# A change to a kernel

A Trainium2 kernel in raw Bass. Each change is traced through the code before it is run; then its result is given, and at the end why.

## The inputs

From the reference program:

~~~python
D_MODEL = 2048
BATCH = 1
SEQ = 256
DEPTH = 1
Q_BLOCK = 128
ROPE_THETA = 10000.0
NORM_EPS = 1e-6
MLA_HEADS = 8
MLA_NOPE_DIM = 128
MLA_ROPE_DIM = 64
MLA_V_DIM = 128
MLA_Q_LORA = 512
MLA_KV_LORA = 256
MLA_OUT = MLA_HEADS * MLA_V_DIM
DIFF_HEADS = 4
DIFF_HEAD_DIM = 128
DIFF_V_DIM = 2 * DIFF_HEAD_DIM
DIFF_W = DIFF_HEADS * 2 * DIFF_HEAD_DIM
DIFF_OUT = DIFF_HEADS * DIFF_V_DIM
MIX_WIDTH = MLA_OUT + DIFF_OUT
IN_SPLITS = (MLA_Q_LORA, MLA_KV_LORA, MLA_ROPE_DIM, DIFF_W, DIFF_W, DIFF_W)
IN_WIDTH = sum(IN_SPLITS)
MEM_TOKENS = 256
X_HEADS = 4
X_HEAD_DIM = 128
X_WIDTH = X_HEADS * X_HEAD_DIM
FFN_HIDDEN = int(math.ceil(8 * D_MODEL / 3 / 256) * 256)
PLE_DIM = 256
HEAD_DIM = 128
ATTN_HEADS = 8
RET_HEADS = 8
ATTN_WIDTH = ATTN_HEADS * HEAD_DIM
RET_WIDTH = RET_HEADS * HEAD_DIM
MIX_WIDTH_2 = ATTN_WIDTH + RET_WIDTH
IN_COLS = 3 * ATTN_WIDTH + 4 * RET_WIDTH
D_FF = -(-(8 * D_MODEL) // (3 * 256)) * 256
MOBA_BLOCK = 256
MOBA_TOPK = 3
MOBA_Q_CHUNK = 32
def setup_inputs(seed=0):
    out = dict(first_inputs(seed))
    for name, value in second_inputs(seed + 1).items():
        if name != "x":
            out[name + "_2"] = value
    return out
def setup_inputs(seed=0):
    import zlib
    import numpy as np
    out = dict(_drawn_inputs(seed))
    spreads = {}
    factors = {'g_q_lat': 8.0,
     'g_kv_lat': 8.0,
     'g_diff_sub': 3.783,
     'g_xattn': 8.0,
     'g_mem': 8.0,
     'g_ffn': 3.384,
     'q_norm_2': 8.0,
     'k_norm_2': 8.0,
     'g_ret_2': 2.997,
     'g_ple_2': 22.25,
     'b_ple_gate_2': 200.0}
    for name, (base, spread) in spreads.items():
        noise = np.random.default_rng([zlib.crc32(name.encode()), seed]).standard_normal(out[name].shape)
        drawn = base * np.exp(spread * noise) if base else spread * noise
        out[name] = __import__('jax').numpy.asarray(drawn.astype(out[name].dtype))
    for name, factor in factors.items():
        out[name] = (out[name] * factor).astype(out[name].dtype)
    return out
~~~

## The kernel

This version passes the check below. Parts that the changes do not touch are left out, as marked.

~~~python
from contextlib import ExitStack, contextmanager
import numpy as np
import concourse.bass as bass
from concourse import mybir
F32 = mybir.dt.float32
F32R = mybir.dt.float32r
I32 = mybir.dt.int32
ALU = mybir.AluOpType
ACT = mybir.ActivationFunctionType
AX = mybir.AxisListType
P = 128
T = 256
TT = T // P
D = 2048
KC = D // P
CB = 4
NB = CB * P
UK = 2
UE = UK * NB
RING = 4
MLA_H, NOPE, ROPE, Q_LAT, KV_LAT = 8, 128, 64, 512, 256
DIFF_H = 4
X_H = 4
A_H = R_H = 8
HID = 5632
PLE = 256
GROUPS = (4, 4, 3)
assert sum(GROUPS) * NB == HID and max(GROUPS) * CB <= KC
LAMBDA_INIT = 0.8 - 0.6 * 1.0
EPS = 1e-6
EPS_DIFF = 1e-5
NEG = -1e30
BCOLS = CB * T
VECTORS = (("g_mix", KC), ("g_q_lat", Q_LAT // P), ("g_kv_lat", KV_LAT // P), ("g_xattn", KC), ("g_mem", KC),
# ... lines 35 to 37 left out
VCOL = {}
for _name, _n in VECTORS:
    VCOL[_name] = sum(n for m, n in VECTORS[:len(VCOL)])
VN = sum(n for _, n in VECTORS)
VCOL["g_both"] = VN
THETA = 10000.0
ROUNDER = 1.5 * 2.0 ** 23
TWO_PI_1 = 6.28125
TWO_PI_2 = round((2 * np.pi - TWO_PI_1) * 2 ** 20) / 2 ** 20
TWO_PI_PARTS = (TWO_PI_1, TWO_PI_2, float(2 * np.pi - TWO_PI_1 - TWO_PI_2))
PI_IN = 3.1415925
C_IDENT, C_MASK, C_FREQ, C_N = 0, P, 2 * P, 2 * P + 4
U_IN = (Q_LAT + 512 + 3 * 1024) // NB * (KC // UK)
U_UQ = 3 * (Q_LAT // P // UK)
U_UKV = 4 * (KV_LAT // P // UK)
U_X = KC // UK
U_RES = D // NB * (KC // UK)
U_XO = D // NB * (CB // UK)
U_MLP = 2 * sum(GROUPS) * (KC // UK) + sum(D // NB * g * CB // UK for g in GROUPS)
U_IN2 = 14 * (KC // UK)
U_PLE = D // NB * (PLE // P // UK)
UNITS = U_IN + U_UQ + U_UKV + 2 * U_X + U_RES + U_X + U_XO + U_MLP + U_IN2 + U_RES + U_MLP + U_PLE + U_RES
AT_MEM = U_IN + U_UQ + U_UKV + RING
AT_DECAY = AT_MEM - RING + 2 * U_X + U_RES + U_X + U_XO + U_MLP + U_IN2 + RING
AT_P = AT_DECAY
N_MEM, N_DECAY, N_P = D * T // P // UE, R_H // 2, 1
RAWS = UNITS + N_MEM + N_DECAY + N_P
class Tally:
    def __init__(self):
        self.fixed, self.per, self.turn = 0, 0, None
    def add(self, n=1):
        self.fixed += n
        return self.value()
    def value(self, back=0):
        if self.turn is None:
            return self.fixed - back
        return self.turn * self.per + (self.fixed - back)
@contextmanager
def turns(engine, n, counts):
    start = {tally: tally.fixed for tally in counts}
    with engine.Fori(0, n) as turn:
        for tally, per in counts.items():
            tally.turn, tally.per = turn, per
        yield turn
    for tally, per in counts.items():
        assert tally.fixed - start[tally] == per, (tally.fixed - start[tally], per)
        tally.fixed += (n - 1) * per
        tally.turn = None
FIRST_JOBS = [("diff", h) for h in range(DIFF_H)] + [("mla", h) for h in range(MLA_H)]
CROSS_JOBS = [("cross", h) for h in range(X_H)]
SECOND_JOBS = [("ret", h) for h in range(R_H)] + [("moba", h) for h in range(A_H)]
JOBS = FIRST_JOBS + CROSS_JOBS + SECOND_JOBS
SCALE = {"mla": (NOPE + ROPE) ** -0.5, "diff": P ** -0.5, "cross": P ** -0.5, "moba": P ** -0.5}
def slot_of(n):
    return (n + (n < len(FIRST_JOBS))) % 2
def nth(n, kinds):
    return sum(kind in kinds for kind, _ in JOBS[:n + 1])
SOFT = ("diff", "mla", "cross", "moba")
KEPT = ("diff", "ret")
SPLIT = ("mla", "cross", "moba")
def outputs_at(n0, n_jobs, step):
    return [n for n in range(n0, n0 + n_jobs) if n - n0 + (1 if JOBS[n][0] == "ret" else 3) == step]
def two_blocks(nc: bass.Bass, stream, x_in, vectors, consts, tables, positions, out):
    with ExitStack() as ctx:
        def sb(name, shape, dt=F32):
            return ctx.enter_context(nc.sbuf_tensor(name, shape, dt))
        def sem(name):
            return ctx.enter_context(nc.semaphore(name))
# ... lines 106 to 113 left out
        heads = sb("heads", [P, 14 * BCOLS])
# ... lines 115 to 129 left out
        acc = ctx.enter_context(nc.psum_tensor("acc", [P, 2, BCOLS], F32))
        pt = ctx.enter_context(nc.psum_tensor("pt", [P, 2, 2 * T], F32))
        po = ctx.enter_context(nc.psum_tensor("po", [P, 2, 2 * T], F32))
# ... lines 133 to 150 left out
        hi_ready = sem("hi_ready")
# ... lines 152 to 163 left out
        head_done = sem("head_done")
        kept_ready = sem("kept_ready")
        head_split = sem("head_split")
# ... lines 167 to 170 left out
        def chunks(t, first, n=CB):
            return t[:, first * T:(first + n) * T]
        def block_of(t, b):
            return t[:, bass.ds(b * BCOLS, BCOLS)]
        def by_chunk(ap):
            return ap.rearrange("p (c t) -> p c t", c=CB)
        def over_chunks(row):
            return row.rearrange("p (o t) -> p o t", o=1).broadcast_to([P, CB, T])
        def gain(name, c):
            return vec[:, bass.ds(c + VCOL[name], 1)]
# ... lines 181 to 186 left out
        DQ, DK, DV, QN, QR, KN, MV, KR = 0, 8, 16, 24, 32, 36, 44, 52
        XK, XV, XQ = 0, 4, 8
        AQ, AK, AV, RQ, RK, RV, RG = 0, 8, 16, 24, 32, 40, 48
        PP = 0
        NU = KC // UK
        NBD = D // NB
        ROTATED_FIRST, ROTATED_SECOND = 6, 8 + 2
# ... lines 194 to 196 left out
            def load(r, slot):
                sp.dma_start(raw[:, slot, :], stream[bass.ds(r, 1)].rearrange("o p n -> (o p) n"))\
                    .then_inc(raw_landed[slot], 16)
            def load_x(b):
                sp.dma_start(block_of(x, b), block_of(x_in, b)).then_inc(x_landed[b], 16)
# ... lines 202 to 219 left out
        def _(pool):
            pool.dma_start(con[:, :], consts).then_inc(con_landed, 16)
            pool.dma_start(tmp_b[:, 0:T].bitcast(I32), positions.rearrange("(o t) -> o t", o=1).broadcast_to([P, T]))\
                .then_inc(con_landed, 16)
            pool.wait_ge(heads_ready, ROTATED_FIRST)
            pool.dma_start(tab[:, :], tables).then_inc(tab_landed, 16)
        @block.tensor
        def _(pe):
# ... lines 228 to 230 left out
            def unit_split():
                u = units.fixed - 1
                extra = (u >= AT_MEM) * N_MEM + (u >= AT_DECAY) * N_DECAY + (u >= AT_P) * N_P
                return units.value() + extra
# ... lines 235 to 271 left out
            def released(n):
                if n >= 0:
                    kind = JOBS[n][0]
                    if kind in KEPT:
                        pe.wait_ge(kept_ready, nth(n, KEPT))
                    else:
                        pe.wait_ge(head_split, nth(n, SPLIT))
            def means_read():
                if means.fixed:
                    pe.wait_ge(ms_ready, means.fixed)
# ... lines 282 to 297 left out
            def added_sums(both=False, src=tmp_c, n=NBD):
                return lambda: token_sums(src, 1, (sums_ready, seen.add(n + 1)), both=both)
            def tile_sums(n, both=False):
                return lambda: token_sums(tmp_c, n, (tile_squares, tiles.add()), both=both)
            def transposed_read():
                means_read()
                if job[0]:
                    pe.wait_ge(probsT_ready, nth(transposed[0], SOFT))
            def head_sums(src, per=1):
                pe.wait_ge(tile_squares, tiles.add())
                transposed_read()
                for h in range(4):
                    for t in range(TT):
                        for c in range(per):
                            at = (h * per + c) * T + t * P
                            last = pe.matmul(pt[:, 0, h * TT + t:h * TT + t + 1], src[:, at:at + P], ones[:, 0:1],
                                             start=h == 0 and t == 0 and c == 0, stop=c == per - 1,
                                             skip_group_check=True)
                last.then_inc(sums_done, 1)
                means.add()
            def spread():
                pe.wait_ge(inverse_ready, spreads.add())
                transposed_read()
                for h in range(4):
                    for t in range(TT):
                        at = h % 2 * T + t * P
                        last = pe.matmul(pt[:, h // 2, at:at + P],
                                         r_head[:, h * TT + t:h * TT + t + 1].broadcast_to([P, P]), ident,
                                         start=h % 2 == 0 and t == 0, stop=True, skip_group_check=True)
                last.then_inc(sums_done, 1)
                means.add()
            transposed = [-1]
            def operand_need(base):
                return lambda ki: (operand_ready, base + ki * UK // CB + 1)
            def residual(n_units, act, need=None, mid=None, peel=False):
                if mid or peel:
                    one_block(n_units, act, need=need, mid=mid)
                    one_block(n_units, act)
                with turns(pe, NBD // 2 - bool(mid or peel), {units: 2 * n_units, blocks: 2}):
                    for _ in range(2):
                        one_block(n_units, act, need=None if mid or peel else need)
# ... lines 339 to 352 left out
            def scores(n):
# ... lines 354 to 368 left out
                for comp in range(2 if kind == "diff" else 1):
                    parts = {"diff": [(DQ + 2 * h + comp, DK + 2 * h + comp)],
                             "mla": [(QN + h, KN + h), (QR + h // 2, KR + h % 2)],
                             "cross": [(XQ + h, XK + h)], "moba": [(AQ + h, AK + h)]}[kind]
# ... lines 373 to 416 left out
            def first_scores():
                assert slot_of(job[0]) == blocks.fixed % 2
                pe.wait_ge(block_taken, blocks.fixed - 1)
                pe.wait_ge(heads_ready, rotated.fixed)
                scores(job[0])
            def attend(n_jobs, at=None, after=None, started=False):
                n0 = job[0]
                pe.wait_ge(block_taken, blocks.fixed)
                for i in range(n_jobs + 3):
                    if started <= i < n_jobs:
                        scores(n0 + i)
                    if at and i in at:
                        at[i]()
                    if 2 <= i < n_jobs + 2:
                        transposes(n0 + i - 2)
                    for n in outputs_at(n0, n_jobs, i):
                        values(n)
                    if after and i in after:
                        after[i]()
# ... lines 436 to 452 left out
            def memory_keys(part, mid=None):
                if part[0] == 0:
                    pe.wait_ge(exp_ready, len(FIRST_JOBS))
                one_block(NU, norm, need=lambda ki: (raw_read, AT_MEM + ki * UK // CB + 1), mid=mid, part=part)
# ... lines 457 to 473 left out
            def both_sums():
                token_sums(tmp_c, 1, (sums_ready, seen.add(2 * NBD + 2)), both=True)
                token_sums(tmp_b, 1, bank=1, both=True)
# ... lines 477 to 489 left out
            def embedding():
                pe.wait_ge(exp_ready, nth(len(JOBS), SOFT))
                one_block(1, norm, need=lambda ki: (raw_read, AT_P + N_MEM + N_DECAY + N_P))
# ... lines 493 to 507 left out
        def _(act):
            raws, units, taken, rows, means, nmaxs = (Tally() for _ in range(6))
            job = [0]
            def take_raw():
                raws.add()
                at = raws.fixed - 1
                turn = at // RING + 1
                if raws.turn is not None:
                    turn = raws.turn * (raws.per // RING) + turn
                act.wait_ge(raw_landed[at % RING], turn * 16)
                return raw[:, at % RING, :]
            def split(n):
                for _ in range(n):
                    if units.turn is None and units.fixed == UNITS:
                        return
                    src = take_raw()
                    units.add()
                    if units.fixed > RING:
                        act.wait_ge(w_used, units.value(RING))
                    act.activation(w_hi[:, (units.fixed - 1) % RING, :], src, ACT.Copy).then_inc(w_hi_ready, 1)
            def roots(r):
                act.wait_ge(ms_ready, means.add())
                act.activation(r, r, ACT.Sqrt).then_inc(root_ready, 1)
            def split_with_root(r):
                split(NU - 2)
                roots(r)
                split(2)
            def wait_taken(n=1):
                act.wait_ge(block_taken, taken.add(n))
            def wait_rows():
                act.wait_ge(rows_ready, rows.add())
            def hi_gained(src, dst, b, name, n=CB):
                for c in range(n):
                    last = act.activation(dst[:, bass.ds(b * BCOLS + c * T, T)], src[:, c * T:(c + 1) * T], ACT.Copy,
                                          scale=gain(name, b * CB + c))
                last.then_inc(hi_ready, 1)
            def squares(src):
                act.activation(tmp_a[:, :], src, ACT.Square).then_inc(squares_ready, 1)
            def swap(half):
                for a in range(0, P, 2 * half):
                    act.activation(tmp_b[a:a + half, :], tmp_a[a + half:a + 2 * half, :], ACT.Copy)
                    last = act.activation(tmp_b[a + half:a + 2 * half, :], tmp_a[a:a + half, :], ACT.Copy)
                last.then_inc(swap_ready, 1)
            def residual_block(b, name):
                wait_taken()
                squares(block_of(x, b))
                hi_gained(block_of(x, b), norm_hi, b, name)
            def residual(n_units, name, peel=0):
                for b in range(peel):
                    split(n_units)
                    residual_block(b, name)
                with turns(act, (NBD - peel) // 2, {units: 2 * n_units, raws: 2 * n_units, taken: 2}) as i:
                    for j in range(2):
                        split(n_units)
                        residual_block(i * 2 + (j + peel), name)
            def mlp(last_gain):
                def pair(i, first=False):
                    if first:
                        split_with_root(r_main[:, 0:T])
                    else:
                        split(NU)
                    wait_taken()
                    act.activation(tmp_b[:, :], tmp_a[:, :], ACT.Sigmoid).then_inc(func_ready, 1)
                    split(NU)
                    taken.add()
                    wait_rows()
                    act.activation(block_of(mix_hi, i), tmp_b[:, :], ACT.Copy).then_inc(hi_ready, 1)
                for g, n in enumerate(GROUPS):
                    nd = n * CB // UK
                    first = int(g == 0)
                    if first:
                        pair(0, True)
                    with turns(act, n - first, {units: 2 * NU, raws: 2 * NU, taken: 2, rows: 1}) as i:
                        pair(i + first)
                    if g < len(GROUPS) - 1:
                        with turns(act, NBD // 2, {units: 2 * nd, raws: 2 * nd, taken: 2}):
                            split(2 * nd)
                            taken.add(2)
                    elif last_gain:
                        residual(nd, last_gain)
                    else:
                        for b in range(NBD):
                            split(nd)
                            wait_taken()
                            squares(block_of(x, b))
                            for c in range(CB):
                                last = act.activation(chunks(tmp_d, c, 1), chunks(x, b * CB + c, 1), ACT.Square,
                                                      scale=gain("g_final", b * CB + c))
                            last.then_inc(squares_ready, 1)
                            hi_gained(block_of(x, b), norm_hi, b, "g_both")
            def exps(n):
                kind, h = JOBS[n]
                if kind == "ret":
                    return
                if n >= 3 and JOBS[n - 3][0] in SOFT:
                    act.wait_ge(trans_done, nth(n - 3, SOFT))
                act.wait_ge(nmax_ready, nth(n, SOFT))
                prob = probs[n % 3]
                for i in range(2 * TT if kind == "diff" else TT):
                    width = (i + 1) * P if kind == "moba" else T
                    last = act.activation(prob[:, i * T:i * T + width], acc[:, slot_of(n), i * T:i * T + width], ACT.Exp,
                                          bias=nmax[:, n % 3, i:i + 1], scale=SCALE[kind],
                                          accum_out=rowsum[:, n % 3, i:i + 1])
                last.then_inc(exp_ready, 1)
            def copy_transposed(n):
                kind, h = JOBS[n]
                if kind == "ret":
                    return
                act.wait_ge(trans_done, nth(n, SOFT))
                if n >= 2:
                    act.wait_ge(head_done, n - 1)
                dst = tmp_c[:, n % 2 * 2 * T:(n % 2 + 1) * 2 * T]
                if kind == "moba":
                    act.activation(dst[:, 0:T], pt[:, n % 2, 0:T], ACT.Copy)
                    last = act.activation(dst[:, T + P:], pt[:, n % 2, T + P:], ACT.Copy)
                else:
                    last = act.activation(dst, pt[:, n % 2, :], ACT.Copy)
                last.then_inc(probsT_ready, 1)
            def keep(n):
                kind, h = JOBS[n]
                act.wait_ge(head_done, n + 1)
                if kind == "diff":
                    act.activation(chunks(heads, DQ + 2 * h, 2), po[:, n % 2, :], ACT.Copy).then_inc(kept_ready, 1)
                elif kind == "ret":
                    act.activation(chunks(heads, RQ + h, 1), po[:, n % 2, 0:T], ACT.Copy).then_inc(kept_ready, 1)
                else:
                    act.activation(chunks(mix_hi, h, 1), po[:, n % 2, 0:T], ACT.Copy).then_inc(hi_ready, 1)
            def attend(n_jobs, at=None, started=False):
                n0 = job[0]
                for i in range(n_jobs + 3):
                    if 2 <= i < n_jobs + 2:
                        copy_transposed(n0 + i - 2)
                    if started <= i < n_jobs:
                        exps(n0 + i)
                    for n in outputs_at(n0, n_jobs, i):
                        keep(n)
                    if at and i in at:
                        at[i]()
                job[0] += n_jobs
            def head_squares(src, dst, kept):
                act.wait_ge(kept_ready, kept)
                act.activation(dst, src, ACT.Square).then_inc(tile_squares, 1)
            def wait_scaled():
                act.wait_ge(ms_ready, means.add())
            def head_hi(first, src, wait=wait_scaled):
                wait()
                act.activation(chunks(mix_hi, first, src.shape[1] // T), src, ACT.Copy).then_inc(kept_hi_ready, 1)
            act.wait_ge(vec_landed, 16)
            def start_hi(b):
                act.wait_ge(x_landed[b], 16)
                hi_gained(block_of(x, b), norm_hi, b, "g_mix")
            def start_squares(b):
                if b:
                    act.wait_ge(sums_ready, b)
                squares(block_of(x, b))
            for b in range(2):
                start_hi(b)
                split(2)
            for b in range(NBD):
                if b < 2:
                    start_hi(b + 2)
                start_squares(b)
                split(1)
            wait_rows()
            act.activation(lam[:, 2:4], lam[:, 2:4], ACT.Exp).then_inc(func_ready, 1)
            split(2)
            roots(r_main[:, :])
            split(2)
            wait_taken()
            act.activation(tmp_c[:, :], tmp_a[:, :], ACT.Square).then_inc(tile_squares, 1)
            hi_gained(tmp_a, mix_hi, 0, "g_q_lat")
            split(4)
            wait_rows()
            act.activation(tab[:, :], tab[:, :], ACT.Sin).then_inc(func_ready, 1)
            split(2)
            roots(r_aux[:, 0:T])
            split(2)
            wait_taken()
            act.activation(tmp_c[:, 0:2 * T], tmp_a[:, 0:2 * T], ACT.Square).then_inc(tile_squares, 1)
            for c in range(KV_LAT // P):
                last = act.activation(chunks(mix_hi, CB + c, 1), chunks(tmp_a, c, 1), ACT.Copy,
                                      scale=gain("g_kv_lat", c))
            last.then_inc(hi_ready, 1)
            split_with_root(r_kv[:, :])
            wait_taken()
            swap(P // 2)
            for _ in range(3):
                split(NU)
                wait_taken()
                swap(P // 2)
            split(4 + 4)
            taken.add(6)
            split(2)
            wait_taken()
            swap(ROPE // 2)
            split(NU)
            taken.add(2)
            split(4)
            exps(0)
            split(4)
            def memory(m):
                hi_gained(take_raw(), norm_hi, m, "g_mem")
            attend(len(FIRST_JOBS), {
                6: lambda: head_squares(chunks(heads, DQ, 8), chunks(heads, DK, 8), DIFF_H),
                7: lambda: roots(r_head[:, :]),
                10: lambda: head_hi(8, chunks(heads, DQ, 8)),
                9: lambda: memory(0), 11: lambda: memory(1), 12: lambda: memory(2), 13: lambda: memory(3)},
                   started=True)
            split_with_root(r_aux[:, :])
            taken.add(2)
            split(NU)
            residual(NU, "g_xattn")
            split_with_root(r_main[:, 0:T])
            taken.add()
            attend(len(CROSS_JOBS))
            residual(CB // UK, "g_ffn")
            mlp(None)
            split(4)
            roots(r_aux[:, :])
            split(2)
            means.add()
            wait_rows()
            act.activation(r_main[:, :], r_main[:, :], ACT.Sqrt).then_inc(root_ready, 1)
            split(2)
            for b in range(4):
                wait_taken()
                act.activation(tmp_b[:, :], tmp_a[:, :], ACT.Square).then_inc(tile_squares, 1)
                split(2)
                roots(r_head[:, :])
                split(2)
                wait_scaled()
                swap(P // 2)
                split(4)
            taken.add(2)
            split(NU)
            with turns(act, 4, {units: NU, raws: NU, taken: 1}):
                split(NU)
                wait_taken()
                swap(P // 2)
            for b in range(2):
                split(NU)
                wait_taken()
                act.activation(tmp_b[:, :], tmp_a[:, :], ACT.Sigmoid).then_inc(func_ready, 1)
            split(2 * NU)
            taken.add(2 + NBD)
            def embedding():
                src = take_raw()
                act.activation(norm_hi[:, 0:2 * T], src[:, 0:2 * T], ACT.Copy).then_inc(hi_ready, 1)
            raws.add(N_DECAY)
            ret_kept = DIFF_H + 4
            attend(len(SECOND_JOBS), {
                4: lambda: head_squares(chunks(heads, RQ), chunks(heads, RK), ret_kept),
                5: lambda: roots(r_head[:, :]),
                8: lambda: (means.add(), head_hi(8, chunks(heads, RQ), wait_rows),
                            head_squares(chunks(heads, RQ + 4), chunks(heads, RK + 4), ret_kept + 4)),
                9: lambda: roots(r_head[:, :]),
                12: lambda: (means.add(), head_hi(12, chunks(heads, RQ + 4), wait_rows)),
                13: embedding, 17: lambda: split(1), 18: lambda: split(1)}, started=True)
            split(2)
            residual(NU, "g_ffn_2")
            mlp("g_ple_2")
            for b in range(NBD):
                if b == 0:
                    split_with_root(r_main[:, 0:T])
                else:
                    split(NU)
                wait_taken()
                for c in range(CB):
                    last = act.activation(chunks(tmp_b, c, 1), chunks(tmp_a, c, 1), ACT.Sigmoid,
                                          bias=gain("b_ple_gate_2", b * CB + c))
                last.then_inc(func_ready, 1)
            assert units.fixed == UNITS and raws.fixed == RAWS
        @block.vector
        def _(dve):
            (raws, units, ends, taken, his, squared, added, sums, roots_n, swaps, funcs, rows, own,
             kept_his, means) = (Tally() for _ in range(15))
            job = [0]
            def link(ins):
                ins.then_inc(dve_done, 1)
                dve.wait_ge(dve_done, own.add())
            def next_raw():
                raws.add()
                return raw[:, (raws.fixed - 1) % RING, :]
            def split(n):
                for _ in range(n):
                    if units.turn is None and units.fixed == UNITS:
                        return
                    src = next_raw()
                    dve.wait_ge(w_hi_ready, units.add())
                    s = (units.fixed - 1) % RING
                    dve.tensor_tensor(w_lo[:, s, :], src, w_hi[:, s, :].bitcast(F32), ALU.subtract)\
                        .then_inc(raw_read, 1)
            def block_end(n_units):
                dve.wait_ge(w_used, ends.add(n_units))
                taken.add()
                return acc[:, (taken.fixed - 1) % 2, :]
            def took(ins):
                ins.then_inc(block_taken, 1)
                dve.wait_ge(block_taken, taken.value())
            def take_scaled(n_units, dst, r):
                src = block_end(n_units)
                took(dve.tensor_tensor(by_chunk(dst), by_chunk(src), over_chunks(r[:, 0:T]), ALU.mult))
            def take_token_major(n_units, first, width, b, r):
                src = block_end(n_units)
                for t in range(TT):
                    at = first * T + t * width + b * NB
                    last = dve.tensor_scalar(heads[:, at:at + NB], src[:, t * NB:(t + 1) * NB],
                                             r[:, T + t:T + t + 1], None, ALU.mult)
                took(last)
            def take_added(n_units, b):
                src = block_end(n_units)
                took(dve.tensor_tensor(block_of(x, b), block_of(x, b), src, ALU.add))
            def root_ready_of(r):
                dve.wait_ge(root_ready, roots_n.add())
                link(dve.reciprocal(r, r))
            def mean_squares(r, src, count, eps):
                dve.wait_ge(sums_done, sums.add())
                dve.tensor_scalar(r, src, 1.0 / count, eps, ALU.mult, ALU.add).then_inc(ms_ready, 1)
                means.add()
            def head_mean_squares(count, eps):
                mean_squares(r_head[:, :], pt[:, 0, 0:4 * TT], count, eps)
            def head_inverses(factor=None):
                dve.wait_ge(root_ready, roots_n.add())
                ins = dve.reciprocal(r_head[:, :], r_head[:, :])
                if factor is not None:
                    link(ins)
                    ins = dve.tensor_scalar(r_head[:, :], r_head[:, :], factor, None, ALU.mult)
                ins.then_inc(inverse_ready, 1)
            def scaled(ins):
                ins.then_inc(ms_ready, 1)
                dve.wait_ge(ms_ready, means.add())
            def token_norm(r, count, both=False):
                w = T + TT if both else T
                mean_squares(r[:, 0:w], po[:, 0, 0:w], count, EPS)
                root_ready_of(r[:, 0:w])
            def split_with_norm(r, count, both=False, late=0):
                split(NU - 2)
                token_norm(r, count, both)
                split(2 - late)
            def add_squares(src=tmp_a, dst=tmp_c):
                dve.wait_ge(squares_ready, squared.add())
                if added.fixed:
                    dve.wait_ge(sums_ready, added.value())
                dve.tensor_tensor(dst[:, :], dst[:, :], src[:, :], ALU.add).then_inc(sums_ready, 1)
                added.add()
            def fold_squares(sums):
                dve.wait_ge(sums_ready, added.value())
                link(dve.tensor_tensor(chunks(sums, 0, 2), chunks(sums, 0, 2), chunks(sums, 2, 2), ALU.add))
                dve.tensor_tensor(chunks(sums, 0, 1), chunks(sums, 0, 1), chunks(sums, 1, 1), ALU.add)\
                    .then_inc(sums_ready, 1)
                added.add()
            def low(dst, src, hi, done=operand_ready):
                dve.wait_ge(hi_ready, his.add())
                dve.tensor_tensor(dst, src, hi.bitcast(F32), ALU.subtract).then_inc(done, 1)
            def low_gained(src, dst, b, name, n=CB, first=0, done=operand_ready):
                dve.wait_ge(hi_ready, his.add())
                dst_hi, dst_lo = dst
                for c in range(n):
                    at = bass.ds(b * BCOLS + (first + c) * T, T)
                    last = dve.scalar_tensor_tensor(out=dst_lo[:, at], in0=src[:, c * T:(c + 1) * T],
                                                    scalar=gain(name, b * CB + c), in1=dst_hi[:, at].bitcast(F32),
                                                    op0=ALU.mult, op1=ALU.subtract)
                last.then_inc(done, 1)
            def rotate(dst, cos, sin):
                dve.tensor_tensor(by_chunk(dst), by_chunk(tmp_a[:, :]), over_chunks(cos), ALU.mult)
                dve.wait_ge(swap_ready, swaps.add())
                link(dve.tensor_tensor(by_chunk(tmp_b[:, :]), by_chunk(tmp_b[:, :]), over_chunks(sin), ALU.mult))
                dve.tensor_tensor(dst, dst, tmp_b[:, :], ALU.add).then_inc(heads_ready, 1)
            def clear_sums(*which):
                for t in which:
                    link(dve.memset(t[:, :], 0.0))
            def residual_block(n_units, b, name):
                split(n_units - 1)
                take_added(n_units, b)
                split(1)
                add_squares()
                low_gained(block_of(x, b), (norm_hi, norm_lo), b, name)
            def residual(n_units, name):
                clear_sums(tmp_c)
                with turns(dve, NBD // 2, {units: 2 * n_units, raws: 2 * n_units, ends: 2 * n_units, taken: 2,
                                           squared: 2, added: 2, his: 2}) as i:
                    for j in range(2):
                        residual_block(n_units, i * 2 + j, name)
                fold_squares(tmp_c)
# ... lines 892 to 986 left out
                                                        scalar=sum_[:, t:t + 1], in1=chunks(prob, TT + t, 1),
                                                        op0=ALU.mult, op1=ALU.add)
                else:
                    for t in range(TT):
                        p = prob[:, t * T:t * T + ((t + 1) * P if kind == "moba" else T)]
                        last = dve.tensor_scalar(p, p, sum_[:, t:t + 1], None, ALU.mult)
                last.then_inc(probs_ready, 1)
            def split_head(n):
                kind, h = JOBS[n]
                if kind in SPLIT:
                    low(chunks(mix_lo, h, 1), po[:, n % 2, 0:T], chunks(mix_hi, h, 1), head_split)
            def attend(n_jobs, at=None, started=False):
                n0 = job[0]
                for i in range(n_jobs + 4):
                    if started <= i < n_jobs:
                        maxima(n0 + i)
                    if 1 + started <= i <= n_jobs:
                        normalise(n0 + i - 1)
                    for n in outputs_at(n0, n_jobs, i - 1):
                        split_head(n)
                    if at and i in at:
                        at[i]()
                job[0] += n_jobs
            def diff_scale():
                dve.wait_ge(sums_done, sums.add())
                for e in range(2):
                    o = chunks(heads, DQ, 8).rearrange("p (h e t) -> p e h t", h=DIFF_H, e=2)[:, e]
                    last = dve.scalar_tensor_tensor(out=o, in0=o, scalar=gain("g_diff_sub", e), in1=by_chunk(both_pt),
                                                    op0=ALU.mult, op1=ALU.mult)
                scaled(last)
            def ret_scale(half):
                o, g = chunks(heads, RQ + 4 * half), chunks(heads, RG + 4 * half)
                dve.wait_ge(sums_done, sums.add())
                for c in range(4):
                    last = dve.scalar_tensor_tensor(out=chunks(o, c, 1), in0=chunks(o, c, 1),
                                                    scalar=gain("g_ret_2", 4 * half + c), in1=chunks(both_pt, c, 1),
                                                    op0=ALU.mult, op1=ALU.mult)
                scaled(last)
                dve.tensor_tensor(o, o, g, ALU.mult).then_inc(rows_ready, 1)
                dve.wait_ge(rows_ready, rows.add())
            def kept_low(first, src):
                n = src.shape[1] // T
                dve.wait_ge(kept_hi_ready, kept_his.add())
                dve.tensor_tensor(chunks(mix_lo, first, n), src, chunks(mix_hi, first, n).bitcast(F32), ALU.subtract)\
                    .then_inc(operand_ready, 1)
            dve.memset(ones[:, :], 1.0)
            dve.memset(chunks(heads, KR, 1)[P // 2:P, :], 0.0)
            dve.memset(chunks(heads, KR + 1, 1)[0:P // 2, :], 0.0)
            clear_sums(tmp_c)
            dve.wait_ge(vec_landed, 16)
            dve.tensor_tensor(lam[:, 0:2], vec[:, VCOL["lambda_q1"]:VCOL["lambda_q1"] + 2],
                              vec[:, VCOL["lambda_k1"]:VCOL["lambda_k1"] + 2], ALU.mult).then_inc(lam_ready, 1)
            dve.tensor_tensor(vec[:, VCOL["g_both"]:VCOL["g_both"] + KC], vec[:, VCOL["g_final"]:VCOL["g_final"] + KC],
                              vec[:, VCOL["g_mix_2"]:VCOL["g_mix_2"] + KC], ALU.mult)
            for b in range(2):
                low_gained(block_of(x, b), (norm_hi, norm_lo), b, "g_mix")
                split(2)
            for b in range(NBD):
                if b < 2:
                    low_gained(block_of(x, b + 2), (norm_hi, norm_lo), b + 2, "g_mix")
                add_squares()
                if b == NBD - 1:
                    fold_squares(tmp_c)
                split(1)
            dve.wait_ge(sums_done, sums.add())
            dve.tensor_copy(lam[:, 2:4], po[:, 1, 0:2]).then_inc(rows_ready, 1)
            dve.wait_ge(rows_ready, rows.add())
            dve.wait_ge(con_landed, 32)
            pos, angle, turn_n = heads[:, 0:T], heads[:, BCOLS:2 * BCOLS], heads[:, 2 * BCOLS:3 * BCOLS]
            link(dve.tensor_copy(pos, tmp_b[:, 0:T].bitcast(I32)))
            for i in range(4):
                last = dve.tensor_scalar(chunks(angle, i, 1), pos, con[:, C_FREQ + i // 2:C_FREQ + i // 2 + 1], None,
                                         ALU.mult)
            link(last)
            dve.wait_ge(func_ready, funcs.add())
            link(dve.tensor_tensor(lam[:, 0:1], lam[:, 3:4], lam[:, 2:3], ALU.subtract))
            link(dve.tensor_scalar(lam[:, 0:1], lam[:, 0:1], -LAMBDA_INIT, None, ALU.add))
            split(2)
            token_norm(r_main, D, True)
            split(2)
            take_scaled(NU, tmp_a[:, :], r_main)
            low_gained(tmp_a, (mix_hi, mix_lo), 0, "g_q_lat")
            for i in range(4):
                last = dve.tensor_scalar(chunks(turn_n, i, 1), chunks(angle, i, 1), 1.0 / (2 * np.pi),
                                         0.25 if i % 2 == 0 else 0.0, ALU.mult, ALU.add)
            link(last)
            link(dve.tensor_scalar(turn_n, turn_n, ROUNDER, None, ALU.add))
            split(1)
            link(dve.tensor_scalar(turn_n, turn_n, -ROUNDER, None, ALU.add))
            for part in TWO_PI_PARTS:
                split(1)
                link(dve.scalar_tensor_tensor(out=angle, in0=turn_n, scalar=-part, in1=angle, op0=ALU.mult,
                                              op1=ALU.add))
            for i in (0, 2):
                last = dve.tensor_scalar(chunks(angle, i, 1), chunks(angle, i, 1), float(np.pi / 2), None, ALU.add)
            link(last)
            dve.tensor_scalar(tab[:, :], angle, PI_IN, -PI_IN, ALU.min, ALU.max).then_inc(rows_ready, 1)
            rows.add()
            split(2)
            token_norm(r_aux, Q_LAT)
            split(2)
            dve.wait_ge(func_ready, funcs.add())
            for i, s in enumerate((sin_w, sin_n)):
                last = dve.tensor_scalar(s, s, con[:, C_FREQ + 2 + i:C_FREQ + 3 + i], None, ALU.mult)
            link(last)
            take_scaled(NU, tmp_a[:, :], r_main)
            low_gained(tmp_a, (mix_hi, mix_lo), 0, "g_kv_lat", n=KV_LAT // P, first=CB)
            link(dve.tensor_tensor(chunks(tmp_a, 2, 2), chunks(tmp_a, 2, 2), chunks(tab, 2, 2), ALU.mult))
            for half in range(2):
                rows_ = slice(half * P // 2, (half + 1) * P // 2)
                last = dve.tensor_tensor(chunks(heads, KR + half, 1)[rows_, :], chunks(tmp_a, 2, 1)[rows_, :],
                                         chunks(tmp_a, 3, 1)[rows_, :], ALU.add)
            last.then_inc(heads_ready, 1)
            split_with_norm(r_kv, KV_LAT, True)
            take_scaled(NU, tmp_a[:, :], r_main)
            rotate(chunks(heads, DQ), cos_w, sin_w)
            for b in range(1, 4):
                split(NU)
                take_scaled(NU, tmp_a[:, :], r_main)
                rotate(chunks(heads, DQ + b * CB), cos_w, sin_w)
            for b in range(2):
                split(1)
                take_scaled(2, chunks(heads, QN + b * CB), r_aux)
                split(1)
            for b in range(2):
                split(1)
                take_scaled(1, chunks(heads, KN + b * CB), r_kv)
            for b in range(2):
                split(1)
                take_token_major(1, MV, 8 * P, b, r_kv)
            split(2)
            take_scaled(2, tmp_a[:, :], r_aux)
            rotate(chunks(heads, QR), cos_n, sin_n)
            split(NU)
            take_token_major(NU, DV, 8 * P, 0, r_main)
            split(4)
            maxima(0)
            split(2)
            normalise(0)
            split(1)
            take_token_major(NU, DV, 8 * P, 1, r_main)
            split(1)
            mem_sums, mem_squares = chunks(heads, DV), chunks(heads, DV + CB)
            def memory(m):
                src = next_raw()
                dve.wait_ge(hi_ready, his.fixed + 1)
                if m:
                    dve.wait_ge(sums_ready, added.value())
                dve.tensor_tensor(mem_squares if m else mem_sums, src, src, ALU.mult).then_inc(sums_ready, 1)
                added.add()
                if m:
                    dve.wait_ge(sums_ready, added.value())
                    dve.tensor_tensor(mem_sums, mem_sums, mem_squares, ALU.add).then_inc(sums_ready, 1)
                    added.add()
                low_gained(src, (norm_hi, norm_lo), m, "g_mem", done=raw_read)
                if m == N_MEM - 1:
                    fold_squares(mem_sums)
            attend(len(FIRST_JOBS), {
                7: lambda: head_mean_squares(2 * P, EPS_DIFF),
                8: lambda: head_inverses(1.0 - LAMBDA_INIT),
                9: diff_scale,
                10: lambda: memory(0), 12: lambda: memory(1), 13: lambda: memory(2),
                14: lambda: memory(3), 15: lambda: kept_low(8, chunks(heads, DQ, 8))}, started=True)
            split_with_norm(r_aux, D, True)
            take_scaled(NU, chunks(heads, XK), r_aux)
            split(NU)
            take_token_major(NU, XV, 4 * P, 0, r_aux)
            residual(NU, "g_xattn")
            split_with_norm(r_main, D, late=1)
            take_scaled(NU, chunks(heads, XQ), r_main)
            split(1)
            attend(len(CROSS_JOBS))
            residual(CB // UK, "g_ffn")
            mlp(None)
            split(4)
            token_norm(r_aux, D, True)
            dve.wait_ge(sums_done, sums.add())
            dve.tensor_scalar(r_main[:, :], po[:, 1, 0:T + TT], 1.0 / D, None, ALU.mult).then_inc(ms_ready, 1)
            means.add()
            link(dve.tensor_tensor(r_kv[:, :], r_aux[:, :], r_aux[:, :], ALU.mult))
            link(dve.tensor_tensor(r_main[:, :], r_main[:, :], r_kv[:, :], ALU.mult))
            dve.tensor_scalar(r_main[:, :], r_main[:, :], EPS, None, ALU.add).then_inc(rows_ready, 1)
            dve.wait_ge(rows_ready, rows.add())
            split(2)
            root_ready_of(r_main[:, :])
            link(dve.tensor_tensor(r_main[:, :], r_main[:, :], r_aux[:, :], ALU.mult))
            split(2)
            take_scaled(NU, tmp_a[:, :], r_main)
            dve.wait_ge(tab_landed, 16)
            for b in range(4):
                split(2)
                head_mean_squares(P, EPS)
                split(1)
                head_inverses()
                split(1)
                dve.wait_ge(sums_done, sums.add())
                scaled(dve.scalar_tensor_tensor(out=tmp_a[:, :], in0=tmp_a[:, :],
                                                scalar=gain("q_norm_2" if b < 2 else "k_norm_2", 0), in1=both_pt,
                                                op0=ALU.mult, op1=ALU.mult))
                split(2)
                rotate(chunks(heads, AQ + b * CB), cos_w, sin_w)
                split(2)
                if b < 3:
                    take_scaled(NU, tmp_a[:, :], r_main)
            for b in range(2):
                take_token_major(NU, AV, 8 * P, b, r_main)
                for c in range(KC // 2 * b, KC // 2 * (b + 1)):
                    xs = chunks(x, c, 1)
                    dve.scalar_tensor_tensor(out=xs, in0=xs, scalar=gain("g_final", c), in1=r_aux[:, 0:T],
                                             op0=ALU.mult, op1=ALU.mult)
                if b == 0:
                    split(NU)
            with turns(dve, 2, {units: 2 * NU, raws: 2 * NU, ends: 2 * NU, taken: 2, swaps: 2, own: 2}) as i:
                for j in range(2):
                    split(NU)
                    take_scaled(NU, tmp_a[:, :], r_main)
                    rotate(block_of(heads, i * 2 + (RQ // CB + j)), cos_n, sin_n)
            for b in range(2):
                split(NU)
                take_scaled(NU, tmp_a[:, :], r_main)
                dve.wait_ge(func_ready, funcs.add())
                dve.tensor_tensor(chunks(heads, RG + b * CB), tmp_a[:, :], tmp_b[:, :], ALU.mult)\
                    .then_inc(heads_ready, 1)
            split(NU)
            take_token_major(NU, RV, 8 * P, 0, r_main)
            split(NU - 1)
            take_token_major(NU, RV, 8 * P, 1, r_main)
            split(1)
            maxima(job[0])
            def embedding_low():
                src = next_raw()
                low(norm_lo[:, 0:2 * T], src[:, 0:2 * T], norm_hi[:, 0:2 * T], raw_read)
            def embedding(b):
                split(1)
                took(dve.tensor_copy(block_of(heads, PP // CB + b), block_end(1)))
            attend(len(SECOND_JOBS), {
                5: lambda: head_mean_squares(P, EPS),
                6: head_inverses,
                7: lambda: ret_scale(0),
                9: lambda: (kept_low(8, chunks(heads, RQ)), head_mean_squares(P, EPS)),
                10: head_inverses,
                11: lambda: ret_scale(1),
                13: lambda: kept_low(12, chunks(heads, RQ + 4)), 14: embedding_low,
                17: lambda: embedding(0), 18: lambda: embedding(1), 19: lambda: embedding(2)}, started=True)
            embedding(3)
            residual(NU, "g_ffn_2")
            mlp("g_ple_2")
            for b in range(NBD):
                if b == 0:
                    split_with_norm(r_main, D)
                else:
                    split(NU)
                take_scaled(NU, tmp_a[:, :], r_main)
                dve.wait_ge(func_ready, funcs.add())
                link(dve.tensor_tensor(tmp_b[:, :], tmp_b[:, :], block_of(heads, b), ALU.mult))
                dve.tensor_tensor(block_of(x, b), block_of(x, b), tmp_b[:, :], ALU.add).then_inc(out_ready, 1)
            assert units.fixed == UNITS and raws.fixed == RAWS
def weight_units(w, columns=None):
    if columns is not None:
        w = w[:, columns]
    k, n = w.shape
    return w.reshape(k // P // UK, UK, P, n // NB, NB).transpose(3, 0, 2, 1, 4).reshape(-1, P, UE)
def chunked(a):
    t, f = a.shape
    return a.T.reshape(f // P, P, t).transpose(1, 0, 2).reshape(P, -1)
def mlp_units(gate, up, down):
    parts, b0 = [], 0
    for n in GROUPS:
        g = weight_units(gate[:, b0 * NB:(b0 + n) * NB]).reshape(n, -1, P, UE)
        u = weight_units(up[:, b0 * NB:(b0 + n) * NB]).reshape(n, -1, P, UE)
        parts += [part for pair in zip(g, u) for part in pair]
        parts.append(weight_units(down[b0 * NB:(b0 + n) * NB]))
        b0 += n
    return parts
def by_head(start, heads, stride, first, width):
    return np.concatenate([start + h * stride + first + np.arange(width) for h in range(heads)])
def decays():
    gamma = 1.0 - 2.0 ** (-5.0 - np.arange(R_H))
    rel = np.arange(T)[None, :] - np.arange(T)[:, None]
    d = np.where(rel >= 0, gamma[:, None, None] ** np.maximum(rel, 0), 0.0) * P ** -0.5
    return d.reshape(R_H // 2, 2, TT, P, T).transpose(0, 3, 1, 2, 4).reshape(R_H // 2, P, UE).astype(np.float32)
def stream_of(a):
    rope0 = Q_LAT + KV_LAT
    rope = rope0 + np.arange(ROPE)
    partner = rope0 + (np.arange(ROPE) + ROPE // 2) % ROPE
    in_cols = np.concatenate([np.arange(rope0), rope, rope, partner, partner,
                              np.arange(rope0 + ROPE, rope0 + ROPE + 3 * 1024)])
    uq_cols = np.concatenate([by_head(0, MLA_H, NOPE + ROPE, 0, NOPE), by_head(0, MLA_H, NOPE + ROPE, NOPE, ROPE)])
    ukv_cols = np.concatenate([by_head(0, MLA_H, 2 * P, 0, P), by_head(0, MLA_H, 2 * P, P, P)])
    ukv = a["w_ukv"][0][:, ukv_cols]
    w_in = weight_units(a["w_in"][0], in_cols)
    values = len(w_in) - 2 * (KC // UK)
    in2_cols = np.concatenate([np.arange(3 * 1024 + 2048), 6 * 1024 + np.arange(1024), 5 * 1024 + np.arange(1024)])
    w_uq = weight_units(a["w_uq"][0], uq_cols)
    rotated = len(w_uq) * 2 // 3
    parts = [w_in[:values], w_uq[:rotated], weight_units(ukv), w_uq[rotated:], w_in[values:],
             weight_units(a["w_xk"][0]), weight_units(a["w_xv"][0]), weight_units(a["w_out"][0]),
             weight_units(a["w_xq"][0]), weight_units(a["w_xo"][0]),
             *mlp_units(a["w_gate"][0], a["w_up"][0], a["w_down"][0]),
             weight_units(a["w_in_2"][0], in2_cols), weight_units(a["w_ple_proj_2"][0]), weight_units(a["w_o_2"][0]),
             *mlp_units(a["w_gate_2"][0], a["w_up_2"][0], a["w_down_2"][0]),
             weight_units(a["w_ple_gate_2"][0])]
    w = np.concatenate(parts)
    assert len(w) == UNITS
    mem = chunked(a["mem"][0]).reshape(P, N_MEM, UE).transpose(1, 0, 2)
    p = chunked(a["p_2"][0, 0])
    p = np.concatenate([p, p], axis=1)[None]
    return np.concatenate([w[:AT_MEM], mem, w[AT_MEM:AT_DECAY], decays(), p, w[AT_DECAY:]])
def vectors_of(a):
    return np.concatenate([np.asarray(a[name]).reshape(n, P).T for name, n in VECTORS], axis=1)
def frequencies(dim):
    return THETA ** -(np.arange(0, dim, 2) / dim)
def constants():
    con = np.zeros((P, C_N), np.float32)
    con[:, C_IDENT:C_IDENT + P] = np.eye(P)
    con[:, C_MASK:C_MASK + P] = np.where(np.arange(P)[None, :] > np.arange(P)[:, None], NEG, 0.0)
    p = np.arange(P)
    con[:, C_FREQ] = frequencies(P)[p % (P // 2)]
    con[:, C_FREQ + 1] = frequencies(ROPE)[p % (ROPE // 2)]
    con[:, C_FREQ + 2] = np.where(p < P // 2, -1.0, 1.0)
    con[:, C_FREQ + 3] = np.where(p % ROPE < ROPE // 2, -1.0, 1.0)
    return con
def second_tables():
    sign = np.where(np.arange(P) < P // 2, -1.0, 1.0)[:, None]
    out = []
    for freq in (frequencies(P), THETA ** -np.linspace(0.0, 1.0, P // 2)):
        freq = freq.astype(np.float32)[np.arange(P) % (P // 2)][:, None]
        angle = (np.arange(T, dtype=np.float32)[None, :] * freq).astype(np.float64)
        out += [np.cos(angle), sign * np.sin(angle)]
    return np.concatenate(out, axis=1).astype(np.float32)
def kernel(**inputs):
# ... lines 1318 to 1326 left out
    for name, value in arrays.items():
        arrays[name] = value = np.ascontiguousarray(value)
        aps.append(nc.dram_tensor(name, value.shape, mybir.dt.from_np(value.dtype), kind="ExternalInput").ap())
    out = nc.dram_tensor("out", (P, KC * T), F32, kind="ExternalOutput").ap()
# ... lines 1331 to 1334 left out
~~~

## The check

Each version is built for the chip and then run in the instruction-level simulator with its race detector on. The run must end, and the outputs must be finite and agree with the reference within bounds. A version can fail by a data race, a semaphore race, a deadlock, NaN or inf, wrong values, a read of memory that it has not written, or a refusal by the build. The simulator fills memory that was never written with NaN and refuses most reads of bytes that still belong to an earlier tile.

## Change 1, to the kernel above

~~~diff
--- before.py
+++ after.py
@@ -711,7 +711,7 @@
                 6: lambda: head_squares(chunks(heads, DQ, 8), chunks(heads, DK, 8), DIFF_H),
                 7: lambda: roots(r_head[:, :]),
                 10: lambda: head_hi(8, chunks(heads, DQ, 8)),
-                9: lambda: memory(0), 11: lambda: memory(1), 12: lambda: memory(2), 13: lambda: memory(3)},
+                8: lambda: memory(0), 9: lambda: memory(1), 11: lambda: memory(2), 12: lambda: memory(3)},
                    started=True)
             split_with_root(r_aux[:, :])
             taken.add(2)
@@ -1145,8 +1145,8 @@
                 7: lambda: head_mean_squares(2 * P, EPS_DIFF),
                 8: lambda: head_inverses(1.0 - LAMBDA_INIT),
                 9: diff_scale,
-                10: lambda: memory(0), 12: lambda: memory(1), 13: lambda: memory(2),
-                14: lambda: memory(3), 15: lambda: kept_low(8, chunks(heads, DQ, 8))}, started=True)
+                10: lambda: (memory(0), memory(1)), 11: lambda: kept_low(8, chunks(heads, DQ, 8)),
+                12: lambda: memory(2), 13: lambda: memory(3)}, started=True)
             split_with_norm(r_aux, D, True)
             take_scaled(NU, chunks(heads, XK), r_aux)
             split(NU)
~~~

### Trace

1. Hunks in order.
 - ACT `attend` for FIRST_JOBS: `memory(0..3)` moves from i = 9, 11, 12, 13 to i = 8, 9, 11, 12. It touches raw, norm_hi and hi_ready; `head_hi` stays at 10.
 - DVE `attend`: `memory(0..3)` moves from i = 10, 12, 13, 14 to i = 10, 10, 12, 13, and `kept_low(8, ...)` from 15 to 11. It touches raw, norm_lo, heads chunks 16..23, mix_lo chunks 8..15, and hi_ready, sums_ready, raw_read, kept_hi_ready and operand_ready.

2. Raw order and slots. `take_raw` and `next_raw` both number raws in program order, and no `split` lies between the four memory calls on either engine, so both still name the same slots. `RING` is 4 and the earlier units were already split, so four loads fit without a memory slot having to be freed first. This closes on `turn = at // RING + 1`.

3. Memory sums. `memory(1)` now follows `memory(0)` directly. Is the read of mem_sums covered? `dve.wait_ge(sums_ready, added.value())` stands before the squares and again before the add, so each write is awaited. Chunks 16..23 are DV, read by values(0..3), which PE issues at i = 3..6; DVE at i = 10 has passed keep and split of later jobs. Job 5's split follows `head_done` 6, and matmuls finish in program order, as the Trainium skill states. Closed.

4. `kept_low` at i = 11 waits on `kept_hi_ready`, raised by `head_hi` at ACT i = 10, after keep(7). keep(7) needs head_done 8, that is values(7) at PE i = 10. By `released`, its bank needs at most the split of job 5, done at DVE i = 9. The DVE work that ACT i = 10 needs comes before DVE i = 11, so the printed lines show no cycle. Bodies of values, scores and maxima are left out.

5. hi_ready is raised by both `hi_gained` and by `keep` for an mla job (`.then_inc(hi_ready, 1)` in the else branch). The consumers only count: `dve.wait_ge(hi_ready, his.add())`. Does the order still match? Let H be the count before the first mla keep. keep(n) runs at ACT i = n + 3, before `at[i]`; split_head(n) at DVE i = n + 4, also before `at[i]`.
 - Before the change, ACT: k4, k5, k6, m0, k7, k8, m1, k9, m2, k10, m3, k11. DVE: s4, s5, s6, m0, s7, s8, m1, s9, m2, s10, m3, s11. They match.
 - After, ACT: i=7 k4 (H+1); i=8 k5 (H+2), m0 (H+3); i=9 k6 (H+4), m1 (H+5); i=10 k7 (H+6); i=11 k8, m2 (H+8); i=12 k9, m3 (H+10); then k10, k11.
 - After, DVE: i=8 s4 (H+1); i=9 s5 (H+2); i=10 s6 (H+3), m0 (H+4), m1 (H+5); i=11 s7 (H+6); i=12 s8, m2 (H+8); i=13 s9, m3 (H+10); then s10, s11.
 The sequences differ at H+3 and H+4 only.

6. The consequence at s6: job 6 is ("mla", 2). `low(chunks(mix_lo, h, 1), po[:, n % 2, 0:T], chunks(mix_hi, h, 1), head_split)` waits hi_ready ≥ H+3, which m0 supplies. keep(6) writes `chunks(mix_hi, 2, 1)` and raises H+4 later on ACT. The subtract may therefore read mix_hi chunk 2 before or during that write.

7. Does another wait order keep(6) before s6? normalise(9), ahead of s6 on DVE, can take the exp of job 9; on ACT i = 9, `exps(9)` is issued before `keep(6)`, so that gives nothing. maxima(10) needs scores(10), issued on PE at i = 10 after values(6). That may cover PE's po write, but keep(6) is an ACT instruction. The visible PE wait involving keep(6) goes through `released(6)`, which itself comes from s6's head_split. copy_transposed(7) on ACT i = 9 also precedes keep(6), so its probsT_ready proves nothing either. `head_hi` and its kept_hi_ready come at i = 10, consumed after s6. scores, maxima and normalise are left out, but every ACT signal they plausibly consume for these jobs is issued before keep(6).

8. The same miss puts ACT's read of `po[:, 0, 0:T]` in keep(6) beside DVE's read of that bank. The Trainium skill says ScalarE and VectorE on one PSUM bank and quadrant at once collide, reads included.

9. DVE m0 waits H+4, beyond its own H+3, so it is safe; m1 takes H+5 exactly; all later pairs match. No wait exceeds the supply, so a deadlock is not likely here.

10. Weighing: the earliest fault is split_head(6) reading mix_hi chunk 2 (and po bank 0) unordered against keep(6). Wrong or stale values could follow, but the race detector should meet the unordered access first. The forecast is a data race.

Verdict before the run: it fails with a data race (chance of passing: 4 in 100).

### Result

The version failed with a data race.

~~~text
PsumBankConflict: PSUM bank conflict (core 0): DVE READ(po) and the earlier Activation READ(po) both use PSUM bank 6, partitions 0-31, and nothing orders them: the earlier instruction is Activation instruction #172 and engine DVE is only synchronized with Activation instructions through #171.
Prior Instruction I-13857 : ACT Activation wait:S[head_done]>=7 out=[dt.float32r@mix_hi_set+512:[[4096, 128], [1, 256]]] in=[dt.float32@po_set:[[1024, 128], [1, 256]], 0, 1, 0] func=ActivationFunctionType.Copy  update:S[hi_ready]++1
Current Instruction I-17376 : DVE TensorTensor wait:S[hi_ready]>=9 out=[dt.float32r@mix_lo_set+512:[[4096, 128], [1, 256]]] in=[dt.float32@po_set:[[1024, 128], [1, 256]], dt.float32@mix_hi_set+512:[[4096, 128], [1, 256]]] op=AluOpType.subtract  update:S[head_split]++1
~~~

## Trying a fix

Steps 5 to 8 found this. DVE TensorTensor waits `hi_ready` ≥ 9, that is H+3 with H = 6; memory(0) at ACT i = 8 supplies it. keep(6), Activation #172, raises 10, so both read `po` bank 0 unordered. The raising order must match again.

~~~diff
--- before.py
+++ after.py
@@ -712,5 +712,5 @@
                 7: lambda: roots(r_head[:, :]),
                 10: lambda: head_hi(8, chunks(heads, DQ, 8)),
-                8: lambda: memory(0), 9: lambda: memory(1), 11: lambda: memory(2), 12: lambda: memory(3)},
+                9: lambda: (memory(0), memory(1)), 11: lambda: memory(2), 12: lambda: memory(3)},
                    started=True)
             split_with_root(r_aux[:, :])
~~~

ACT now raises k4, k5, k6, m0, m1, k7, k8, m2, k9, m3, k10, k11, exactly the order in which DVE counts. Job 6's split gets keep(6)'s increment. The Vector hunk stays, and memory(1) to memory(3) stay earlier on ACT. No count, slot or buffer total changes, and ACT i = 9 needs nothing from DVE i = 10. What remains is the earlier `kept_low` and `memory` against PE waits in left-out lines; that risk looks small. Chance of passing: 91 in 100.

The patched version passed the check.

The pass confirms the order of counts, in the simulator only; the patched version was not run on a chip. It cures the fault and adds no wait: `low` for job 6 now gets keep(6)'s own increment. It gives up moving memory(0) on ACT, back at i = 9 as before the change. That ACT i = 9 needs nothing from DVE i = 10 leaned on left-out PE and DVE bodies. No other printed place needs mending.

## Why change 1 failed

`hi_ready` is a plain count that ACT raises both in `hi_gained` and, for mla jobs, in `keep`. DVE consumes it by `his.add()`, so the data that the k-th wait on DVE guards must be done on ACT by the k-th increment. A wait that counts further than its own data, as memory(0)'s in step 9, is safe if the count is reached. Before the change, memory(0) followed keep(6) on ACT and split_head(6) on DVE, and that protected both `po` and `mix_hi` chunk 2.

The fault can occur on a chip too. The Trainium skill's PSUM page says ScalarE and VectorE reads of one bank and quadrant at once raise `PSUM_COLLISION` and mostly return wrong data. The subtract also reads `mix_hi` chunk 2, which keep(6) writes.

The trace in hindsight. The forecast was right. Step 5 decided it: its two sequences hold, and the patched version passes once they match. Step 8 named the access pair that was reported. Step 6 put the stale `mix_hi` read first, which the same missing order also allows; the patched version has neither fault. Step 7 leaned on the left-out bodies of scores, maxima and normalise. The message settles that doubt: no path from them orders DVE behind keep(6). Step 4's view that moving `kept_low` makes no cycle fits the patched version, which keeps it at 11.

To carry over. When callbacks are moved in two engines' loops that share one counted semaphore, list the increments and the waits in each engine's program order, including those of the loop body itself, and check that each wait's count takes in the increment for the data it guards. Matching them one to one is the simple way to get this; a wait for a higher count is also safe if it makes no cycle.
